# A change to a kernel

A Trainium2 kernel in Tile for eight cores. Each change is traced through the code before it is run; then its result is given, and at the end why.

## The inputs

From the reference program:

~~~python
D_MODEL = 1024
BATCH = 1
SEQ = 512
DEPTH = 1
MEM_LEN = 256
SSM_WIDTH = 512
SSM_GROUP = 16
SSM_GROUPS = SSM_WIDTH // SSM_GROUP
SSM_STATE = 64
SSM_DT_MIN = 1e-3
SSM_DT_MAX = 1e-1
SSM_EIG_CLIP = -1e-4
N_HEADS = 16
N_KV_HEADS = 4
HEAD_DIM = 64
GQA_GROUP = N_HEADS // N_KV_HEADS
CMP_BLOCK = 32
CMP_STRIDE = 16
CMP_HIDDEN = 256
SLC_BLOCK = 64
SLC_TOP_N = 8
WINDOW = 512
Q_BLOCK = 64
SEL_BIG = 1e9
X_HEADS = 4
X_HEAD_DIM = D_MODEL // X_HEADS
D_FF = 256 * ((8 * D_MODEL + 3 * 256 - 1) // (3 * 256))
DEEPNORM_ALPHA = (2.0 * DEPTH) ** 0.25
DEEPNORM_BETA = (8.0 * DEPTH) ** -0.25
LN_EPS = 1e-5
Q_WIDTH = N_HEADS * HEAD_DIM
KV_WIDTH = 2 * N_KV_HEADS * HEAD_DIM
IN_SPLITS = (SSM_WIDTH, Q_WIDTH, KV_WIDTH, KV_WIDTH, KV_WIDTH, 3 * N_HEADS, 2 * D_MODEL)
IN_WIDTH = sum(IN_SPLITS)
kernel_name = "hybrid_s5_nsa_deepnorm_layer"
~~~

## The kernel

This version passes the check below. Parts that the changes do not touch are left out, as marked.

~~~python
import contextlib
import math
import numpy as np
import ml_dtypes
from concourse import mybir, bass
BF = mybir.dt.bfloat16
F32 = mybir.dt.float32
ACT = mybir.ActivationFunctionType
ALU = mybir.AluOpType
AX = mybir.AxisListType.X
G8 = [list(range(8))]
AXES = ("core_a", "core_b", "hbm")
ALPHA = 2.0 ** 0.25
EPS = 1e-5
NEG = -1e30
MAGIC = 12582912.0
GC = 0.7978845608028654
def input_shard_spec():
    return {
        "x": (None, AXES, None),
        "ssm_a_re": (None, AXES, None),
        "ssm_a_im": (None, AXES, None),
# ... lines 23 to 30 left out
def _hilo(v):
    hi = np.float32(v).astype(ml_dtypes.bfloat16).astype(np.float32)
    lo = (np.float32(v) - hi).astype(ml_dtypes.bfloat16).astype(np.float32)
    return hi, lo
def _pack(cols, dt):
    off, arr, o = {}, [], 0
    for k, v in cols.items():
        off[k] = (o, v.shape[1])
        arr.append(v)
        o += v.shape[1]
    return np.concatenate(arr, 1).astype(dt), off
def _tables():
# ... lines 43 to 47 left out
    for nm, s in (("a8", 8 * ALPHA), ("a1", ALPHA)):
# ... lines 49 to 55 left out
    end = n[None, None, :] * 16 + 31
# ... lines 57 to 59 left out
    f["eps1"] = np.tile(np.array([[0.0, EPS]], np.float32), (128, 1))
    f["eps64"] = np.tile(np.array([[0.0, 64 * EPS]], np.float32), (128, 1))
# ... lines 62 to 79 left out
def kernel(tc, ins, outs):
# ... lines 81 to 87 left out
    kr_d = nc.inline_tensor(kr_np, "tab_kr")
    kc_d = nc.inline_tensor(kc_np, "tab_kc")
    V, S, P, T, SY = nc.vector, nc.scalar, nc.gpsimd, nc.tensor, nc.sync
    SYNC = mybir.DependencyInfo(mybir.DependencyClass.Sync, mybir.DependencyReason.DATA)
    with (
        tc.tile_pool(name="sb", bufs=1) as sb,
        tc.tile_pool(name="wk", bufs=2) as wk,
        tc.tile_pool(name="ps", bufs=4, space=bass.MemoryType.PSUM) as ps,
    ):
        def bank(name, tag="bank", bufs=4):
            return ps.tile([128, 512], F32, tag=tag, name=name, bufs=bufs)
        def bankb(name, tag="bank", bufs=4):
            return ps.tile([128, 1024], BF, tag=tag, name=name, bufs=bufs)
        phase = contextlib.ExitStack()
        early = phase.enter_context(tc.tile_pool(name="early", bufs=1))
        ew = phase.enter_context(tc.tile_pool(name="ew", bufs=2))
        def sbt(shape, dt, name):
            return sb.tile(shape, dt, name=name)
        def et(shape, dt, name, **kw):
            return early.tile(shape, dt, name=name, **kw)
        def bcast(o, i, pattern, kind):
            with tc.collective(replica_groups=G8, shared_outs=[o], sems=1) as cc:
                (r,) = cc.sems
                inc = cc.remote_dma_broadcast_einops(o, i, remote_sem=r, **{kind: pattern})
                cc.wait_inc(r, inc, acquire=[o])
        def ld(o, i, after=None, eng=None):
            d = (eng or SY).dma_start(out=o, in_=i)
            if after is not None:
                tc.add_manual_dep(d.ins, after.ins.name, SYNC, reason="load order")
            return d
        pid = SY.partition_id()
        kvh = pid // 2
        par = pid % 2
        xs = sbt([128, 512], BF, "xs")
        ld(xs[0:64, :], ins["x"][0, :, 0:512])
# ... lines 123 to 127 left out
        c2 = sbt([128, c2_np.shape[1]], BF, "c2")
        def cbm(k):
            if k in c1o:
                return c1[:, c1o[k][0]:c1o[k][0] + 128]
            return c2[:, c2o[k][0]:c2o[k][0] + 128]
        def cfm(k):
            o, n = fo[k]
            return cf[:, o:o + n]
        ident = cbm("ident")
# ... lines 137 to 139 left out
        w_in = ins["w_in"][0].rearrange("(k p) c -> p k c", p=128)
# ... lines 141 to 143 left out
        for j, nm in enumerate(("ssm_a_re", "ssm_a_im")):
# ... lines 145 to 151 left out
        ka = et([68, 2, 512], BF, "ka")
# ... lines 153 to 161 left out
        for j, base in enumerate((2048, 2560)):
            ld(wv[:, :, j * 64:j * 64 + 64], w_in[:, :, bass.ds(base + 256 + kvh * 64, 64)])
        ld(wv[:, :, 128:134], w_in[:, :, bass.ds(3072 + pid * 6, 6)])
        qa = et([68, 2, 512], BF, "qa")
        ld(qa[64:68], q_d[bass.ds(pid, 1)].rearrange("o r h t -> (o r) h t"))
        for j in range(2):
            ld(sC[:, j], ins[("ssm_c_re", "ssm_c_im")[j]][0].rearrange("g c n -> (g c) n"))
        def ln_norm(src, eps, o):
            n = o.name
            st = wk.tile([128, 6], F32, tag="ln_st", name="st_" + n)
            V.bn_stats(out=st[:], in_=src)
            mv = wk.tile([128, 2], F32, tag="ln_mv", name="mv_" + n)
            V.bn_aggr(out=mv[:], in_=st[:])
            V.scalar_tensor_tensor(out=mv[:, 1:2], in0=mv[:, 0:1], scalar=mv[:, 0:1], in1=mv[:, 1:2], op0=ALU.mult, op1=ALU.add)
            pp = bank("lnp_" + n)
            T.matmul(pp[:, 0:2], lhsT=cfm("pair"), rhs=mv[:], start=True, stop=True)
            ms = wk.tile([128, 2], F32, tag="ln_ms", name="ms_" + n)
            V.tensor_tensor(out=ms[:], in0=pp[:, 0:2], in1=cfm(eps), op=ALU.add)
            var = wk.tile([128, 1], F32, tag="ln_var", name="var_" + n)
            V.scalar_tensor_tensor(out=var[:], in0=ms[:, 0:1], scalar=ms[:, 0:1], in1=ms[:, 1:2], op0=ALU.mult, op1=ALU.subtract, reverse1=True)
            rs = wk.tile([128, 1], F32, tag="ln_rs", name="rs_" + n)
            P.tensor_tensor(out=rs[:], in0=var[:], in1=cfm("nhalf"), op=ALU.pow)
            for c in range(2):
                V.tensor_scalar(out=o[:, c * 256:c * 256 + 256], in0=src[:, c * 256:c * 256 + 256], scalar1=ms[:, 0:1], scalar2=rs[:],
                                op0=ALU.subtract, op1=ALU.mult)
        def ln_to_T(src, eps, gv, bv, o, nm):
            hn = wk.tile([128, 512], BF, tag="ln_hn", name="hn_" + nm)
            ln_norm(src, eps, hn[:])
            last = []
            for c in range(2):
                pt = bankb(f"lnt{c}_" + nm)
                for j2 in range(2):
                    j = c * 2 + j2
                    T.transpose(pt[:, j2 * 128:j2 * 128 + 128], hn[:, j * 128:j * 128 + 128], ident)
                for j2 in range(2):
                    j = c * 2 + j2
                    V.tensor_scalar(out=o[:, j, :], in0=pt[:, j2 * 128:j2 * 128 + 64], scalar1=gv[:, j:j + 1], scalar2=bv[:, j:j + 1],
                                    op0=ALU.mult, op1=ALU.add)
                    a = S.activation(o[:, 4 + j, :], pt[:, j2 * 128 + 64:j2 * 128 + 128], ACT.Identity, scale=gv[:, 4 + j:5 + j], bias=bv[:, 4 + j:5 + j])
            return a
        pve = bankb("vecE")
        T.transpose(pve[:, 0:16], vre[:], ident[0:16, 0:16])
        veE = sbt([128, 16], F32, "veE")
        V.tensor_copy(out=veE[:], in_=pve[:, 0:16])
        hT0 = sbt([128, 8, 64], BF, "hT0")
        go = ln_to_T(xs[:], "eps1", veE[:, 0:8], veE[:, 8:16], hT0[:], "e")
        hA = et([128, 8, 512], BF, "hA")
        bcast(hA[:], hT0[:], "R p k t -> S p k (R t)", "repeat")
# ... lines 210 to 213 left out
        vrow = sbt([40, 128], BF, "vrow")
        vo = {}
        r0 = 0
        for nm in ("ln1_g", "ln1_b", "ln2_g", "ln2_b"):
# ... lines 218 to 228 left out
        pos_nat = et([64, 64], BF, "pos_nat")
# ... lines 230 to 240 left out
        for j in range(2):
            ld(wxk[:, j], w_xkv[:, :, bass.ds(j * 1024 + kvh * 256, 256)], go)
        wxq = et([128, 8, 256], BF, "wxq")
        ld(wxq[:], ins["xattn_w_q"][0].rearrange("(k p) c -> p k c", p=128)[:, :, bass.ds(kvh * 256, 256)], go)
        wxo = et([128, 2, 1024], BF, "wxo")
        for j in range(2):
            ld(wxo[:, j, :], ins["xattn_w_o"][0, bass.ds(kvh * 256 + j * 128, 128), :], go)
        wm = et([128, 8, 2, 128], BF, "wm")
        for j in range(2):
            ld(wm[:, :, j, :], w_in[:, :, bass.ds(3120 + j * 1024 + pid * 128, 128)], go)
        def loadw(nm, kt, n, parts, after):
            t = sbt([128, kt, n], BF, "w_" + nm)
            src = ins[nm][0].rearrange("(k p) c -> p k c", p=128)
            st = kt // parts
            for i in range(parts):
                ld(t[:, i * st:(i + 1) * st, :], src[:, i * st:(i + 1) * st, :], after)
            return t
        wglu = loadw("ssm_w_glu", 4, 512, 1, go)
        wso = loadw("ssm_w_out", 4, 1024, 2, go)
        wno = loadw("nsa_w_out", 8, 1024, 4, go)
        wo = loadw("w_out", 8, 1024, 4, go)
        pt_ = bank("tpos", tag="py", bufs=1)
        T.matmul(pt_[:], lhsT=cbm("ones")[64:66, :], rhs=ka[64:66, 0, :], start=True, stop=True)
        dt_ = et([128, 2], F32, "dt_")
        d_ = S.activation(dt_[:], ldt[:], ACT.Exp)
        tc.add_manual_dep(d_.ins, go.ins.name, SYNC, reason="after the first norm")
        lre = et([128, 2], F32, "lre")
        V.tensor_scalar(out=lre[:], in0=sA[:, 0, :], scalar1=-1e-4, scalar2=None, op0=ALU.min)
        aim = et([128, 2], F32, "aim")
        V.tensor_copy(out=aim[:], in_=sA[:, 1, :])
        xr = et([128, 2], F32, "xr")
        V.tensor_tensor(out=xr[:], in0=lre[:], in1=dt_[:], op=ALU.mult)
# ... lines 273 to 275 left out
        V.tensor_tensor(out=th[:], in0=aim[:], in1=dt_[:], op=ALU.mult)
        kk = et([128, 2], F32, "kk")
        V.tensor_scalar(out=kk[:], in0=th[:], scalar1=1.0 / (2 * math.pi), scalar2=MAGIC, op0=ALU.mult, op1=ALU.add)
        V.tensor_scalar(out=kk[:], in0=kk[:], scalar1=-MAGIC, scalar2=None, op0=ALU.add)
        nu = et([128, 2], F32, "nu")
        V.scalar_tensor_tensor(out=nu[:], in0=kk[:], scalar=-6.28125, in1=th[:], op0=ALU.mult, op1=ALU.add)
        V.scalar_tensor_tensor(out=nu[:], in0=kk[:], scalar=-(2 * math.pi - 6.28125), in1=nu[:], op0=ALU.mult, op1=ALU.add)
        V.tensor_scalar(out=nu[:], in0=nu[:], scalar1=1.0 / (2 * math.pi), scalar2=None, op0=ALU.mult)
        sc = et([128, 2, 2, 512], BF, "sc")
        SCL = 6.283185
        for tr in range(2):
            for st in range(2):
                y1 = ew.tile([128, 512], F32, tag="ssm_tmp", name=f"twy{tr}{st}", bufs=4)
                S.activation(y1[:], pt_[:], ACT.Identity, scale=nu[:, st:st + 1], bias=cfm("quarter") if tr else 0.0)
                k1 = ew.tile([128, 512], F32, tag="ssm_tmp", name=f"twk{tr}{st}", bufs=4)
                V.tensor_scalar(out=k1[:], in0=y1[:], scalar1=MAGIC, scalar2=-MAGIC, op0=ALU.add, op1=ALU.add)
                V.tensor_tensor(out=y1[:], in0=y1[:], in1=k1[:], op=ALU.subtract)
                S.activation(sc[:, tr, st, :], y1[:], ACT.Sin, scale=SCL)
        s1 = et([128, 2], F32, "s1")
        S.activation(s1[:], nu[:], ACT.Sin, scale=SCL)
        sh = et([128, 2], F32, "sh")
        S.activation(sh[:], nu[:], ACT.Sin, scale=SCL / 2)
        f_ = et([128, 2, 2], F32, "f_")
        nr = et([128, 2], F32, "nr")
# ... lines 300 to 303 left out
        V.tensor_tensor(out=t0[:], in0=sh[:], in1=sh[:], op=ALU.mult)
        V.scalar_tensor_tensor(out=t0[:], in0=t0[:], scalar=-2.0, in1=mag[:], op0=ALU.mult, op1=ALU.mult)
        V.scalar_tensor_tensor(out=nr[:], in0=mag[:], scalar=-1.0, in1=t0[:], op0=ALU.add, op1=ALU.add)
        V.tensor_tensor(out=li[:], in0=mag[:], in1=s1[:], op=ALU.mult)
        V.tensor_tensor(out=t0[:], in0=lre[:], in1=lre[:], op=ALU.mult)
        V.tensor_tensor(out=t1[:], in0=aim[:], in1=aim[:], op=ALU.mult)
        V.tensor_tensor(out=dn[:], in0=t0[:], in1=t1[:], op=ALU.add)
        V.reciprocal(out=dn[:], in_=dn[:])
        V.tensor_tensor(out=t0[:], in0=nr[:], in1=lre[:], op=ALU.mult)
        V.tensor_tensor(out=t1[:], in0=li[:], in1=aim[:], op=ALU.mult)
        V.tensor_tensor(out=t0[:], in0=t0[:], in1=t1[:], op=ALU.add)
        V.tensor_tensor(out=f_[:, 0], in0=t0[:], in1=dn[:], op=ALU.mult)
        V.tensor_tensor(out=t0[:], in0=li[:], in1=lre[:], op=ALU.mult)
        V.tensor_tensor(out=t1[:], in0=nr[:], in1=aim[:], op=ALU.mult)
        V.tensor_tensor(out=t0[:], in0=t0[:], in1=t1[:], op=ALU.subtract)
        V.tensor_tensor(out=f_[:, 1], in0=t0[:], in1=dn[:], op=ALU.mult)
        def proj(w, m, name, **kw):
            p = bank(name, **kw)
            for k in range(8):
                T.matmul(p[0:m, :], lhsT=w(k), rhs=hA[:, k, :], start=k == 0, stop=k == 7)
            return p
        pq = proj(lambda k: wq[:, k, :], 128, "pq")
        S.activation(qa[0:64, 0, :], pq[0:64, :], ACT.Copy, scale=0.125)
        V.tensor_scalar(out=qa[0:64, 1, :], in0=pq[64:128, :], scalar1=0.125, scalar2=None, op0=ALU.mult)
        pk = proj(lambda k: wkk[:, k, :], 128, "pk")
        S.copy(ka[0:64, 0, :], pk[0:64, :])
        V.tensor_copy(out=ka[0:64, 1, :], in_=pk[64:128, :])
        pu = proj(lambda k: wu[:, k, :], 64, "pu")
        uT = et([64, 512], BF, "uT")
        S.copy(uT[:], pu[0:64, :])
        bbT = et([64, 2, 2, 128], BF, "bbT")
        fr = f_[:, 0].unsqueeze(2).to_broadcast([128, 2, 16])
# ... lines 336 to 349 left out
        V.tensor_copy(out=bbT[:].rearrange("p a b c -> p (a b c)"), in_=pB[0:64, 0:512])
# ... lines 351 to 353 left out
        for ri in range(2):
            ck = et([64, 4, 64], BF, f"cblk_{ri}")
            cdep = V.tensor_tensor(out=ck[:], in0=sC[:, ri, :].unsqueeze(1).to_broadcast([64, 4, 64]),
                            in1=indC.unsqueeze(2).to_broadcast([64, 4, 64]), op=ALU.mult)
            tc.add_manual_dep(cdep.ins, go.ins.name, SYNC, reason="after the first norm")
            for st in range(2):
                T.transpose(pC[:, (ri * 2 + st) * 64:(ri * 2 + st) * 64 + 64],
                            ck[:, 2 * st:2 * st + 2, :].rearrange("p g n -> p (g n)"), ident[0:64, 0:64])
        V.tensor_copy(out=cT[:, 0].rearrange("p s c -> p (s c)"), in_=pC[:, 0:128])
        V.tensor_scalar(out=cT[:, 1:3].rearrange("p a s c -> p (a s c)"), in0=pC[:, 0:256], scalar1=-1.0, scalar2=None, op0=ALU.mult)
        va = et([128, 4, 2, 65], BF, "va")
        P.memset(va[:, :, :, 64:65], 0.5)
# ... lines 366 to 370 left out
        g2T = et([64, 512], BF, "g2T")
        g2r = sbt([64, 8, 64], BF, "g2r")
# ... lines 373 to 388 left out
        def ssm_gen():
            for ri in range(2):
                for st in range(2):
                    pb = bank(f"pbu{ri}{st}")
                    T.matmul(pb[:], lhsT=bbT[:, ri, st, :], rhs=uT[:], start=True, stop=True)
                    S.copy(bu[:, ri, st, :], pb[:])
            yield
            tmps = []
            for o in range(2):
                a1 = ew.tile([128, 2, 512], BF, tag="ssm_tmp", name=f"ssmt{o}a", bufs=4)
                a2 = ew.tile([128, 2, 512], BF, tag="ssm_tmp", name=f"ssmt{o}b", bufs=4)
                V.tensor_tensor(out=a1[:], in0=bu[:, o], in1=sc[:, 1], op=ALU.mult)
                (V, P)[o].tensor_tensor(out=a2[:], in0=bu[:, 1 - o], in1=sc[:, 0], op=ALU.mult)
                tmps.append((a1, a2))
            yield
            prs = []
            plan = [(0, 1, 0), (0, 0, 2), (1, 0, 1), (1, 1, 2)]
            for o in range(2):
                a1, a2 = tmps[o]
                V.tensor_tensor(out=gg[:, o], in0=a1[:], in1=a2[:], op=ALU.add if o == 0 else ALU.subtract)
                for st in range(2):
                    V.tensor_tensor_scan(out=gs[:, o, st, :], data0=mag[:, st:st + 1].to_broadcast([128, 512]), data1=gg[:, o, st, :],
                                         initial=0.0, op0=ALU.mult, op1=ALU.add)
                    if st == 0:
                        yield
                for i in range(2 * o, 2 * o + 2):
                    ri, tr, cv = plan[i]
                    pr = ew.tile([128, 2, 512], BF, tag="ssm_tmp", name=f"ssmp{i}", bufs=4)
                    (P, P, V, V)[i].tensor_tensor(out=pr[:], in0=gs[:, ri], in1=sc[:, tr], op=ALU.mult)
                    prs.append(pr)
                yield
            yield
            py = bank("py", tag="py", bufs=1)
            for i, (ri, tr, cv) in enumerate(plan):
                for st in range(2):
                    T.matmul(py[0:64, :], lhsT=cT[:, cv, st, :], rhs=prs[i][:, st, :], start=(i == 0 and st == 0), stop=(i == 3 and st == 1))
            yield
            yx = et([64, 512], F32, "yx")
            sDf = et([64, 1], F32, "sDf")
            V.tensor_copy(out=sDf[:], in_=sD[:])
            V.scalar_tensor_tensor(out=yx[:], in0=uT[:], scalar=sDf[:], in1=py[0:64, :], op0=ALU.mult, op1=ALU.add)
            gq = et([64, 512], F32, "gq")
            S.activation(gq[:], yx[:], ACT.Square)
            S.activation(gq[:], gq[:], ACT.Identity, scale=0.044715, bias=1.0)
            V.tensor_tensor(out=gq[:], in0=gq[:], in1=yx[:], op=ALU.mult)
            S.activation(gq[:], gq[:], ACT.Tanh, scale=GC)
            V.scalar_tensor_tensor(out=g2T[:], in0=gq[:], scalar=1.0, in1=yx[:], op0=ALU.add, op1=ALU.mult)
            bcast(g2r[:], g2T[:], "R p (S t) -> S p R t", "rearrange")
            yield
        vecs = sbt([128, 40], F32, "vecs")
        hb = sbt([128, 4], F32, "hbglu")
        def cmp_gen():
            pvv = bankb("vecT", tag="py", bufs=1)
            T.transpose(pvv[:, 0:40], vrow[:], ident[0:40, 0:40])
            T.transpose(pvv[0:64, 64:128], pos_nat[:], ident[0:64, 0:64])
            V.tensor_copy(out=vecs[:], in_=pvv[:, 0:40])
            V.tensor_scalar(out=hb[:], in0=vecs[:, 32:36], scalar1=0.5, scalar2=None, op0=ALU.mult)
            V.tensor_copy(out=posT[0:64, :], in_=pvv[0:64, 64:96])
            V.tensor_copy(out=posT[64:128, :], in_=pvv[0:64, 96:128])
            pc = proj(lambda k: wc[:, k, :], 128, "pc")
            xc = et([128, 32, 32], BF, "xc")
            pcv = pc[:].rearrange("p (n s) -> p s n", s=16)
# ... lines 451 to 513 left out
            V.tensor_tensor(out=cfc[:], in0=rlc[:], in1=tzv[:, :, :, 0], op=ALU.mult)
            poc = bank("poc")
            for qt in range(4):
                T.matmul(poc[:, qt * 128:qt * 128 + 128], lhsT=pct[:, qt * 128:qt * 128 + 128], rhs=vcb[:], start=True, stop=True)
            yield
            V.tensor_tensor(out=ocs[:], in0=poc[:].rearrange("p (q h d) -> p q h d", q=4, h=2),
                            in1=cfc[:].unsqueeze(3).to_broadcast([128, 4, 2, 64]), op=ALU.mult)
            yield
        kvA = sbt([128, 8, 2, 1024], BF, "kvA")
        fold_out = []
        def fold_gen():
            memT = et([128, 8, 128], BF, "memT")
            pmt = bankb("pmt")
            for k in range(8):
                T.transpose(pmt[:, k * 128:k * 128 + 128], mem[:, k * 128:k * 128 + 128], ident)
            S.copy(memT[:].rearrange("p k m -> p (k m)"), pmt[:])
            yield
            pkv = bank("pkv")
            for j in range(2):
                for d in range(2):
                    for k in range(8):
                        T.matmul(pkv[:, (j * 2 + d) * 128:(j * 2 + d) * 128 + 128], lhsT=wxk[:, j, k, d * 128:d * 128 + 128], rhs=memT[:, k, :],
                                 start=k == 0, stop=k == 7)
            kvT = et([128, 2, 2, 128], BF, "kvT")
            S.activation(kvT[:, 0].rearrange("p a b -> p (a b)"), pkv[:, 0:256], ACT.Copy, scale=1.0 / 16)
            S.copy(kvT[:, 1].rearrange("p a b -> p (a b)"), pkv[:, 256:512])
            yield
            wqT = et([128, 2, 8, 128], BF, "wqT", tag="sh1")
            for d in range(2):
                pw = bankb(f"pwq{d}")
                for k in range(8):
                    T.transpose(pw[:, k * 128:k * 128 + 128], wxq[:, k, d * 128:d * 128 + 128], ident)
                S.copy(wqT[:, d].rearrange("p k m -> p (k m)"), pw[:])
                yield
            ab = et([128, 2, 1024], BF, "ab", tag="sh2")
            for c in range(2):
                pa = bank(f"pfa{c}")
                for k in range(4):
                    for d in range(2):
                        T.matmul(pa[:, k * 128:k * 128 + 128], lhsT=wqT[:, d, c * 4 + k, :], rhs=kvT[:, 0, d, :], start=d == 0, stop=d == 1)
                S.copy(ab[:, 0, c * 512:c * 512 + 512], pa[:])
                yield
            for c in range(2):
                pb = bank(f"pfb{c}")
                for d in range(2):
                    T.matmul(pb[:], lhsT=kvT[:, 1, d, :], rhs=wxo[:, d, c * 512:c * 512 + 512], start=d == 0, stop=d == 1)
                S.copy(ab[:, 1, c * 512:c * 512 + 512], pb[:])
            fold_out.append(ab)
            yield
        tmr = sbt([128, 8, 2, 64], BF, "tmr")
        def mixg_gen():
            tm = et([128, 2, 512], BF, "tm")
            for j in range(2):
                pm = proj(lambda k: wm[:, k, j, :], 128, f"pm{j}")
                S.activation(tm[:, j, :], pm[:], ACT.Tanh, scale=0.5)
                yield
            bcast(tmr[:], tm[:], "R p j (S t) -> S p R j t", "rearrange")
            yield
        m1 = sbt([128, 8, 64], BF, "m1")
        def glu_gen():
            gT2 = et([128, 4, 64], BF, "gT2")
            g2v = g2r[:].rearrange("p (k e) t -> p k e t", e=2)
            V.tensor_copy(out=gT2[0:64], in_=g2v[:, :, 0, :])
            S.copy(gT2[64:128], g2v[:, :, 1, :])
            pg = bank("pglu", tag="py", bufs=1)
            for ct in range(4):
                for kt in range(4):
                    T.matmul(pg[:, ct * 64:ct * 64 + 64], lhsT=wglu[:, kt, ct * 128:ct * 128 + 128], rhs=gT2[:, kt, :], start=kt == 0, stop=kt == 3)
            tg = et([128, 4, 64], BF, "tg")
            for ct in range(4):
                S.activation(tg[:, ct, :], pg[:, ct * 64:ct * 64 + 64], ACT.Tanh, bias=hb[:, ct:ct + 1], scale=0.25)
            y4 = et([128, 4, 64], BF, "y4")
            V.scalar_tensor_tensor(out=y4[:], in0=tg[:], scalar=1.0, in1=gT2[:], op0=ALU.add, op1=ALU.mult)
            yield
            pys = bank("pys", tag="py", bufs=1)
            for ct in range(8):
                for kt in range(4):
                    T.matmul(pys[:, ct * 64:ct * 64 + 64], lhsT=wso[:, kt, ct * 128:ct * 128 + 128], rhs=y4[:, kt, :], start=kt == 0, stop=kt == 3)
            yield
            V.scalar_tensor_tensor(out=m1[:], in0=tmr[:, :, 0, :], scalar=1.0, in1=pys[:].rearrange("p (k t) -> p k t", k=8), op0=ALU.add, op1=ALU.mult)
            yield
        oT = et([128, 512], BF, "oT")
        pos_t = {}
        pend = []
        def att_a(grp):
# ... lines 599 to 608 left out
            nm = ew.tile([128, 4], F32, tag="nm", name="nm" + nm_, bufs=3)
            V.tensor_reduce(out=nm[:, 0:nu], in_=p1[:, 0:nu * n].rearrange("p (u n) -> p u n", u=nu), axis=AX, op=ALU.max, negate=True)
            dg = ew.tile([128, 4, 128], BF, tag="dg", name="dg" + nm_, bufs=3)
# ... lines 612 to 614 left out
        def att_b(grp, dg):
# ... lines 616 to 629 left out
            pt = ew.tile([128, 512], BF, tag="pt", name="pt" + nm_, bufs=3)
            S.activation(pt[:, 0:nu * n], p2[:, 0:nu * n], ACT.Exp)
            return pt
        def att_c(grp, pt):
            qt, units = grp
            n = (qt + 1) * 128
            qs = slice(qt * 128, qt * 128 + 128)
            if units[0] == 0:
                pos_t[qt] = bank(f"po{qt}", tag="po", bufs=2)
            po = pos_t[qt]
            for i, un in enumerate(units):
                for kt in range(qt + 1):
                    T.matmul(po[:, un * 65:un * 65 + 65], lhsT=pt[:, i * n + kt * 128:i * n + kt * 128 + 128], rhs=va[:, kt, un // 2, :],
                             start=kt == 0, stop=kt == qt)
            if units[-1] != 3:
                return
            pov = po[:, 0:260].rearrange("p (k h d) -> p k h d", k=2, h=2)
            rl = ew.tile([128, 2, 2], F32, tag="rl", name=f"rl{qt}")
            V.reciprocal(out=rl[:], in_=pov[:, :, :, 64])
            V.tensor_tensor(out=rl[:], in0=rl[:], in1=tzv[:, qt, :, 1:3].rearrange("p h z -> p z h"), op=ALU.mult)
            os_ = ew.tile([128, 2, 2, 64], BF, tag="os", name=f"os{qt}", bufs=3)
            V.tensor_tensor(out=os_[:], in0=pov[:, :, :, 0:64], in1=rl[:].unsqueeze(3).to_broadcast([128, 2, 2, 64]), op=ALU.mult)
            pend.append((qt, os_))
        def att_d():
            qt, os_ = pend.pop(0)
            qs = slice(qt * 128, qt * 128 + 128)
            for kd in range(2):
                T.matmul(pot[:, qs], lhsT=os_[:, kd].rearrange("p h d -> p (h d)"), rhs=ident, start=po_first[0], stop=False, skip_group_check=True)
                po_first[0] = False
        groups = [(0, [0, 1, 2, 3]), (1, [0, 1]), (1, [2, 3])] + [(qt, [u]) for qt in (2, 3) for u in range(4)]
        ssm, cmpb, fold, mixg, glu = ssm_gen(), cmp_gen(), fold_gen(), mixg_gen(), glu_gen()
        def step(g):
            return next(g, "end") != "end"
        step(ssm)
        dgs, pts = {}, {}
        N = len(groups)
        for i in range(N + 2):
            if i < N:
                dgs[i] = att_a(groups[i])
            if i == 0:
                v_proj()
            step(ssm)
            if 0 <= i - 1 < N:
                pts[i - 1] = att_b(groups[i - 1], dgs[i - 1])
            if pend:
                att_d()
            if i >= 2:
                step(cmpb)
            if i >= 5:
                step(fold)
            if i >= 10:
                step(mixg)
            if i >= 11:
                step(glu)
            if 0 <= i - 2 < N:
                att_c(groups[i - 2], pts[i - 2])
        for g in (ssm, cmpb, mixg, fold, glu):
            while step(g):
                pass
        att_d()
        for qt in range(4):
            T.matmul(pot[:, qt * 128:qt * 128 + 128], lhsT=ocs[:, qt].rearrange("p h d -> p (h d)"), rhs=ident, start=False, stop=True, skip_group_check=True)
        oc = S.copy(oT[:], pot[:])
        oTr = sbt([128, 8, 64], BF, "oTr")
        bcast(oTr[:], oT[:], "R p (S t) -> S p R t", "rearrange")
        bcast(kvA[:], fold_out[0][:], "R p j c -> S p R j c", "repeat")
        phase.close()
        late = phase.enter_context(tc.tile_pool(name="late", bufs=1, reuse_waits="tile"))
        def lt(shape, dt, name):
            return late.tile(shape, dt, name=name)
        def resid(p, hT, key):
            first = [True, True]
            for s in ("h", "l"):
                for k in range(8):
                    hf = k // 4
                    T.matmul(p[hf * 64:hf * 64 + 64, (k % 4) * 128:(k % 4) * 128 + 128], lhsT=hT[:, k, :], rhs=cbm(key + s),
                             start=first[hf], stop=False, skip_group_check=True)
                    first[hf] = False
        def tokproj(p, aT, w):
            for k in range(8):
                for hf in range(2):
                    T.matmul(p[hf * 64:hf * 64 + 64, :], lhsT=aT(k), rhs=w(k, hf),
                             start=False, stop=k == 7, skip_group_check=True)
        def gvec(nm):
            return vecs[:, vo[nm]:vo[nm] + 8]
        pr1 = bank("pr1", tag="one", bufs=1)
        resid(pr1, hT0, "a8")
        mx = lt([128, 8, 64], BF, "mx")
        m2 = lt([128, 8, 64], BF, "m2")
        for c in range(2):
            pyn = bank(f"pyn{c}")
            for c4 in range(4):
                ct = c * 4 + c4
                for kt in range(8):
                    T.matmul(pyn[:, c4 * 64:c4 * 64 + 64], lhsT=wno[:, kt, ct * 128:ct * 128 + 128], rhs=oTr[:, kt, :], start=kt == 0, stop=kt == 7)
            hs = slice(c * 4, c * 4 + 4)
            V.scalar_tensor_tensor(out=m2[:, hs], in0=tmr[:, hs, 1, :], scalar=1.0, in1=pyn[:, 0:256].rearrange("p (k t) -> p k t", k=4), op0=ALU.add, op1=ALU.mult)
            V.tensor_tensor(out=mx[:, hs], in0=m1[:, hs], in1=m2[:, hs], op=ALU.add)
        tokproj(pr1, lambda k: mx[:, k, :], lambda k, hf: wo[:, k, hf * 512:hf * 512 + 512])
        h1T = lt([128, 8, 64], BF, "h1T")
        h1o = ln_to_T(pr1[:], "eps64", gvec("ln1_g"), gvec("ln1_b"), h1T[:], "1")
        wf = lt([128, 8, 2, 352], BF, "wf")
        w_f = ins["ffn_w_in"][0].rearrange("(k p) c -> p k c", p=128)
        for j in range(2):
            for i in range(2):
                ld(wf[:, i * 4:i * 4 + 4, j, :], w_f[:, i * 4:i * 4 + 4, bass.ds(j * 2816 + pid * 352, 352)], h1o)
        w2 = lt([128, 3, 1024], BF, "w2")
        ld(w2[:, 0:2, :], ins["ffn_w_out"][0, 0:256, :].rearrange("(k p) c -> p k c", p=128), h1o)
        ld(w2[0:96, 2, :], ins["ffn_w_out"][0, 256:352, :], h1o)
        g3 = lt([128, 2, 512], BF, "g3")
        for j, nm in enumerate(("ln3_g", "ln3_b")):
            for hf in range(2):
                ld(g3[hf * 64:hf * 64 + 64, j, :], ins[nm][0, hf * 512:hf * 512 + 512].partition_broadcast(64), h1o)
        pxs = bank("pxs")
        for k in range(8):
            for hf in range(2):
                T.matmul(pxs[hf * 64:hf * 64 + 64, :], lhsT=h1T[:, k, :], rhs=kvA[:, 4 * hf:4 * hf + 4, 0, k * 128:k * 128 + 128],
                         start=k == 0, stop=k == 7)
        pr2 = bank("pr2", tag="one", bufs=1)
        resid(pr2, h1T, "a1")
        xm = lt([128, 2], F32, "xm")
        V.tensor_reduce(out=xm[:], in_=pxs[:].rearrange("p (h m) -> p h m", h=2), axis=AX, op=ALU.max, negate=True)
        xp = lt([128, 2, 256], BF, "xp")
        xl = lt([128, 2], F32, "xl")
# ... lines 754 to 756 left out
        for hl in range(2):
            S.activation(xp[:, hl, :], pxs[:, hl * 256:hl * 256 + 256], ACT.Exp, bias=xm[:, hl:hl + 1], accum_out=xl[:, hl:hl + 1])
            V.reciprocal(out=xr2[:, hl:hl + 1], in_=xl[:, hl:hl + 1])
            V.tensor_scalar(out=xp[:, hl, :], in0=xp[:, hl, :], scalar1=xr2[:, hl:hl + 1], scalar2=None, op0=ALU.mult)
            for m in range(2):
                T.transpose(pxt[:, (hl * 2 + m) * 128:(hl * 2 + m) * 128 + 128], xp[:, hl, m * 128:m * 128 + 128], ident)
            V.tensor_copy(out=xpT[:, hl].rearrange("p b c d -> p (b c d)"), in_=pxt[:, hl * 256:hl * 256 + 256])
        order = [hf * 4 + hl * 2 + m for hl in range(2) for m in range(2) for hf in range(2)]
        tokproj(pr2, lambda k: xpT[:, order[k] // 2 % 2, order[k] % 2, order[k] // 4, :],
                lambda k, oh: kvA[:, order[k], 1, oh * 512:oh * 512 + 512])
        h2T = lt([128, 8, 64], BF, "h2T")
        ln_to_T(pr2[:], "eps1", gvec("ln2_g"), gvec("ln2_b"), h2T[:], "2")
        h2A = lt([128, 8, 512], BF, "h2A")
        bcast(h2A[:], h2T[:], "R p k t -> S p k (R t)", "repeat")
        pr3 = bank("pr3", tag="one", bufs=1)
        resid(pr3, h2T, "a1")
        act = lt([128, 3, 512], BF, "act")
        for ft in range(3):
            sz = 128 if ft < 2 else 96
            pgu = []
            for j in range(2):
                p = bank(f"pf{ft}{j}")
                for k in range(8):
                    T.matmul(p[0:sz, :], lhsT=wf[:, k, j, ft * 128:ft * 128 + sz], rhs=h2A[:, k, :], start=k == 0, stop=k == 7)
# ... lines 781 to 785 left out
        with tc.collective(replica_groups=G8, shared_outs=[y[:] for y in yrs], sems=4) as cc:
            sems = cc.sems
            incs = []
            def land(piece):
                cc.wait_inc(sems[piece], incs[piece], acquire=[yrs[piece][:]])
                for c2_ in range(2):
                    ct = piece * 2 + c2_
                    hf = ct // 4
                    for r in range(8):
                        T.matmul(pr3[hf * 64:hf * 64 + 64, (ct % 4) * 128:(ct % 4) * 128 + 128], lhsT=yrs[piece][:, r, c2_, :], rhs=ident,
                                 start=False, stop=r == 7, skip_group_check=True)
            for piece in range(4):
                yT = lt([128, 2, 512], BF, f"yT{piece}")
                for c2_ in range(2):
# ... lines 800 to 806 left out
                    else:
                        V.tensor_copy(out=yT[:, c2_, :], in_=p[:])
                incs.append(cc.remote_dma_broadcast_einops(yrs[piece][:], yT[:], remote_sem=sems[piece], rearrange="R p c (S t) -> S p R c t"))
                if piece >= 1:
                    land(piece - 1)
            land(3)
        on = lt([128, 512], F32, "on")
        ln_norm(pr3[:], "eps1", on[:])
        ob = lt([128, 2, 256], BF, "ob")
        oAs = [lt([128, 8, 256], BF, f"oA{c}") for c in range(2)]
        with tc.collective(replica_groups=G8, shared_outs=[o[:] for o in oAs], sems=2) as cc:
            sems = cc.sems
            incs = []
            for c in range(2):
                cs = slice(c * 256, c * 256 + 256)
                V.tensor_tensor(out=on[:, cs], in0=on[:, cs], in1=g3[:, 0, cs], op=ALU.mult)
                V.tensor_tensor(out=ob[:, c, :], in0=on[:, cs], in1=g3[:, 1, cs], op=ALU.add)
                incs.append(cc.remote_dma_broadcast_einops(oAs[c][:], ob[:, c, :], remote_sem=sems[c], repeat="R p c -> S p R c"))
            for c in range(2):
                cc.wait_inc(sems[c], incs[c], acquire=[oAs[c][:]])
        for c in range(2):
            for hf in range(2):
                ld(out[0, :, hf * 512 + c * 256:hf * 512 + c * 256 + 256].rearrange("(r t) c -> t r c", t=64), oAs[c][hf * 64:hf * 64 + 64, :, :],
                   eng=(SY, S)[hf])
        phase.close()
~~~

## The check

Each version is built for the chip and then run in the instruction-level simulator with its race detector on. The run must end, and the outputs must be finite and agree with the reference within bounds. A version can fail by a data race, a semaphore race, a deadlock, NaN or inf, wrong values, a read of memory that it has not written, or a refusal by the build. The simulator fills memory that was never written with NaN and refuses most reads of bytes that still belong to an earlier tile. Tile gives a tile its slot at its first write; tiles of one tag take their slots in the order in which the code first writes them, while other ready work may be reordered; a deadlock over slots is found when the kernel is built. The race detector takes semaphore waits and drains, with what follows from them, as order. Queue order serves between TensorE's matmuls and transposes, except in the row-tile case below; on another engine it does not order a compute instruction's write after an earlier compute instruction's read, whatever the distance. It also counts as data races, when nothing orders them, two engines on one PSUM bank and 32-partition quadrant, reads included; two matmuls from different row tiles of one tiling mode into one bank and quadrant; and two Pool instructions in which different Q7 cores both read or both write the same 16 partitions, the cores being counted from each operand's start partition. A wait on an engine's compute instruction covers its earlier compute instructions. Most reads of SBUF or PSUM bytes last written under another tensor's name are refused, padding included.

## Change 1, to the kernel above

~~~diff
--- before.py
+++ after.py
@@ -88,6 +88,7 @@
     kr_d = nc.inline_tensor(kr_np, "tab_kr")
     kc_d = nc.inline_tensor(kc_np, "tab_kc")
     V, S, P, T, SY = nc.vector, nc.scalar, nc.gpsimd, nc.tensor, nc.sync
+    NOSYNC = mybir.DependencyInfo(mybir.DependencyClass.NoSync, mybir.DependencyReason.DATA)
     SYNC = mybir.DependencyInfo(mybir.DependencyClass.Sync, mybir.DependencyReason.DATA)
     with (
         tc.tile_pool(name="sb", bufs=1) as sb,
@@ -99,6 +100,7 @@
         def bankb(name, tag="bank", bufs=4):
             return ps.tile([128, 1024], BF, tag=tag, name=name, bufs=bufs)
         phase = contextlib.ExitStack()
+        phase2 = contextlib.ExitStack()
         early = phase.enter_context(tc.tile_pool(name="early", bufs=1))
         ew = phase.enter_context(tc.tile_pool(name="ew", bufs=2))
         def sbt(shape, dt, name):
@@ -110,6 +112,8 @@
                 (r,) = cc.sems
                 inc = cc.remote_dma_broadcast_einops(o, i, remote_sem=r, **{kind: pattern})
                 cc.wait_inc(r, inc, acquire=[o])
+        def behind(later, earlier):
+            tc.add_manual_dep(later.ins, earlier.ins.name, NOSYNC, reason="issue order")
         def ld(o, i, after=None, eng=None):
             d = (eng or SY).dma_start(out=o, in_=i)
             if after is not None:
@@ -167,7 +171,11 @@
         for j in range(2):
             ld(sC[:, j], ins[("ssm_c_re", "ssm_c_im")[j]][0].rearrange("g c n -> (g c) n"))
         def ln_norm(src, eps, o):
-            n = o.name
+            ms, rs = ln_stats(src, eps, o.name)
+            for c in range(2):
+                V.tensor_scalar(out=o[:, c * 256:c * 256 + 256], in0=src[:, c * 256:c * 256 + 256], scalar1=ms[:, 0:1], scalar2=rs[:],
+                                op0=ALU.subtract, op1=ALU.mult)
+        def ln_stats(src, eps, n):
             st = wk.tile([128, 6], F32, tag="ln_st", name="st_" + n)
             V.bn_stats(out=st[:], in_=src)
             mv = wk.tile([128, 2], F32, tag="ln_mv", name="mv_" + n)
@@ -181,22 +189,28 @@
             V.scalar_tensor_tensor(out=var[:], in0=ms[:, 0:1], scalar=ms[:, 0:1], in1=ms[:, 1:2], op0=ALU.mult, op1=ALU.subtract, reverse1=True)
             rs = wk.tile([128, 1], F32, tag="ln_rs", name="rs_" + n)
             P.tensor_tensor(out=rs[:], in0=var[:], in1=cfm("nhalf"), op=ALU.pow)
-            for c in range(2):
-                V.tensor_scalar(out=o[:, c * 256:c * 256 + 256], in0=src[:, c * 256:c * 256 + 256], scalar1=ms[:, 0:1], scalar2=rs[:],
-                                op0=ALU.subtract, op1=ALU.mult)
+            return ms, rs
+        ln_last = [None]
+        def warm(n, after):
+            pd = bank("warm", tag="py", bufs=1)
+            for _ in range(n):
+                behind(T.matmul(pd[:], lhsT=ident, rhs=xs[:], start=True, stop=True), after)
         def ln_to_T(src, eps, gv, bv, o, nm):
             hn = wk.tile([128, 512], BF, tag="ln_hn", name="hn_" + nm)
             ln_norm(src, eps, hn[:])
-            last = []
             for c in range(2):
                 pt = bankb(f"lnt{c}_" + nm)
                 for j2 in range(2):
                     j = c * 2 + j2
-                    T.transpose(pt[:, j2 * 128:j2 * 128 + 128], hn[:, j * 128:j * 128 + 128], ident)
+                    ln_last[0] = T.transpose(pt[:, j2 * 128:j2 * 128 + 128], hn[:, j * 128:j * 128 + 128], ident)
                 for j2 in range(2):
                     j = c * 2 + j2
                     V.tensor_scalar(out=o[:, j, :], in0=pt[:, j2 * 128:j2 * 128 + 64], scalar1=gv[:, j:j + 1], scalar2=bv[:, j:j + 1],
                                     op0=ALU.mult, op1=ALU.add)
+                    if j == 1:
+                        V.tensor_scalar(out=o[:, 4 + j, :], in0=pt[:, j2 * 128 + 64:j2 * 128 + 128], scalar1=gv[:, 4 + j:5 + j], scalar2=bv[:, 4 + j:5 + j],
+                                        op0=ALU.mult, op1=ALU.add)
+                        continue
                     a = S.activation(o[:, 4 + j, :], pt[:, j2 * 128 + 64:j2 * 128 + 128], ACT.Identity, scale=gv[:, 4 + j:5 + j], bias=bv[:, 4 + j:5 + j])
             return a
         pve = bankb("vecE")
@@ -245,9 +259,8 @@
         wxo = et([128, 2, 1024], BF, "wxo")
         for j in range(2):
             ld(wxo[:, j, :], ins["xattn_w_o"][0, bass.ds(kvh * 256 + j * 128, 128), :], go)
-        wm = et([128, 8, 2, 128], BF, "wm")
-        for j in range(2):
-            ld(wm[:, :, j, :], w_in[:, :, bass.ds(3120 + j * 1024 + pid * 128, 128)], go)
+        wm = et([128, 8, 256], BF, "wm")
+        ld(wm[:], w_in[:, :, bass.ds(3120 + pid * 256, 256)], go)
         def loadw(nm, kt, n, parts, after):
             t = sbt([128, kt, n], BF, "w_" + nm)
             src = ins[nm][0].rearrange("(k p) c -> p k c", p=128)
@@ -259,8 +272,9 @@
         wso = loadw("ssm_w_out", 4, 1024, 2, go)
         wno = loadw("nsa_w_out", 8, 1024, 4, go)
         wo = loadw("w_out", 8, 1024, 4, go)
-        pt_ = bank("tpos", tag="py", bufs=1)
-        T.matmul(pt_[:], lhsT=cbm("ones")[64:66, :], rhs=ka[64:66, 0, :], start=True, stop=True)
+        pt_ = bank("tpos")
+        tpos = T.matmul(pt_[:], lhsT=cbm("ones")[64:66, :], rhs=ka[64:66, 0, :], start=True, stop=True)
+        behind(tpos, ln_last[0])
         dt_ = et([128, 2], F32, "dt_")
         d_ = S.activation(dt_[:], ldt[:], ACT.Exp)
         tc.add_manual_dep(d_.ins, go.ins.name, SYNC, reason="after the first norm")
@@ -280,7 +294,7 @@
         nu = et([128, 2], F32, "nu")
         V.scalar_tensor_tensor(out=nu[:], in0=kk[:], scalar=-6.28125, in1=th[:], op0=ALU.mult, op1=ALU.add)
         V.scalar_tensor_tensor(out=nu[:], in0=kk[:], scalar=-(2 * math.pi - 6.28125), in1=nu[:], op0=ALU.mult, op1=ALU.add)
-        V.tensor_scalar(out=nu[:], in0=nu[:], scalar1=1.0 / (2 * math.pi), scalar2=None, op0=ALU.mult)
+        nu_last = V.tensor_scalar(out=nu[:], in0=nu[:], scalar1=1.0 / (2 * math.pi), scalar2=None, op0=ALU.mult)
         sc = et([128, 2, 2, 512], BF, "sc")
         SCL = 6.283185
         for tr in range(2):
@@ -290,7 +304,7 @@
                 k1 = ew.tile([128, 512], F32, tag="ssm_tmp", name=f"twk{tr}{st}", bufs=4)
                 V.tensor_scalar(out=k1[:], in0=y1[:], scalar1=MAGIC, scalar2=-MAGIC, op0=ALU.add, op1=ALU.add)
                 V.tensor_tensor(out=y1[:], in0=y1[:], in1=k1[:], op=ALU.subtract)
-                S.activation(sc[:, tr, st, :], y1[:], ACT.Sin, scale=SCL)
+                sh_i = S.activation(sc[:, tr, st, :], y1[:], ACT.Sin, scale=SCL)
         s1 = et([128, 2], F32, "s1")
         S.activation(s1[:], nu[:], ACT.Sin, scale=SCL)
         sh = et([128, 2], F32, "sh")
@@ -317,10 +331,14 @@
         V.tensor_tensor(out=t1[:], in0=nr[:], in1=aim[:], op=ALU.mult)
         V.tensor_tensor(out=t0[:], in0=t0[:], in1=t1[:], op=ALU.subtract)
         V.tensor_tensor(out=f_[:, 1], in0=t0[:], in1=dn[:], op=ALU.mult)
+        junk = et([128, 2], F32, "junk")
+        behind(S.activation(junk[:], nu[:], ACT.Exp, scale=0.0), sh_i)
+        warm(12, ln_last[0])
+        proj_last = [None]
         def proj(w, m, name, **kw):
             p = bank(name, **kw)
             for k in range(8):
-                T.matmul(p[0:m, :], lhsT=w(k), rhs=hA[:, k, :], start=k == 0, stop=k == 7)
+                proj_last[0] = T.matmul(p[0:m, :], lhsT=w(k), rhs=hA[:, k, :], start=k == 0, stop=k == 7)
             return p
         pq = proj(lambda k: wq[:, k, :], 128, "pq")
         S.activation(qa[0:64, 0, :], pq[0:64, :], ACT.Copy, scale=0.125)
@@ -329,6 +347,7 @@
         S.copy(ka[0:64, 0, :], pk[0:64, :])
         V.tensor_copy(out=ka[0:64, 1, :], in_=pk[64:128, :])
         pu = proj(lambda k: wu[:, k, :], 64, "pu")
+        first_proj = proj_last[0]
         uT = et([64, 512], BF, "uT")
         S.copy(uT[:], pu[0:64, :])
         bbT = et([64, 2, 2, 128], BF, "bbT")
@@ -355,7 +374,7 @@
             ck = et([64, 4, 64], BF, f"cblk_{ri}")
             cdep = V.tensor_tensor(out=ck[:], in0=sC[:, ri, :].unsqueeze(1).to_broadcast([64, 4, 64]),
                             in1=indC.unsqueeze(2).to_broadcast([64, 4, 64]), op=ALU.mult)
-            tc.add_manual_dep(cdep.ins, go.ins.name, SYNC, reason="after the first norm")
+            behind(cdep, nu_last)
             for st in range(2):
                 T.transpose(pC[:, (ri * 2 + st) * 64:(ri * 2 + st) * 64 + 64],
                             ck[:, 2 * st:2 * st + 2, :].rearrange("p g n -> p (g n)"), ident[0:64, 0:64])
@@ -433,14 +452,16 @@
             V.tensor_tensor(out=gq[:], in0=gq[:], in1=yx[:], op=ALU.mult)
             S.activation(gq[:], gq[:], ACT.Tanh, scale=GC)
             V.scalar_tensor_tensor(out=g2T[:], in0=gq[:], scalar=1.0, in1=yx[:], op0=ALU.add, op1=ALU.mult)
-            bcast(g2r[:], g2T[:], "R p (S t) -> S p R t", "rearrange")
+            send("g", g2T[:])
+            yield
+            land("g")
             yield
         vecs = sbt([128, 40], F32, "vecs")
         hb = sbt([128, 4], F32, "hbglu")
         def cmp_gen():
             pvv = bankb("vecT", tag="py", bufs=1)
-            T.transpose(pvv[:, 0:40], vrow[:], ident[0:40, 0:40])
-            T.transpose(pvv[0:64, 64:128], pos_nat[:], ident[0:64, 0:64])
+            behind(T.transpose(pvv[:, 0:40], vrow[:], ident[0:40, 0:40]), first_proj)
+            behind(T.transpose(pvv[0:64, 64:128], pos_nat[:], ident[0:64, 0:64]), first_proj)
             V.tensor_copy(out=vecs[:], in_=pvv[:, 0:40])
             V.tensor_scalar(out=hb[:], in0=vecs[:, 32:36], scalar1=0.5, scalar2=None, op0=ALU.mult)
             V.tensor_copy(out=posT[0:64, :], in_=pvv[0:64, 64:96])
@@ -519,7 +540,7 @@
             V.tensor_tensor(out=ocs[:], in0=poc[:].rearrange("p (q h d) -> p q h d", q=4, h=2),
                             in1=cfc[:].unsqueeze(3).to_broadcast([128, 4, 2, 64]), op=ALU.mult)
             yield
-        kvA = sbt([128, 8, 2, 1024], BF, "kvA")
+        kvA = [sbt([128, 8, 1024], BF, f"kvA{j}") for j in range(2)]
         fold_out = []
         def fold_gen():
             memT = et([128, 8, 128], BF, "memT")
@@ -553,6 +574,7 @@
                         T.matmul(pa[:, k * 128:k * 128 + 128], lhsT=wqT[:, d, c * 4 + k, :], rhs=kvT[:, 0, d, :], start=d == 0, stop=d == 1)
                 S.copy(ab[:, 0, c * 512:c * 512 + 512], pa[:])
                 yield
+            send("A", ab[:, 0, :])
             for c in range(2):
                 pb = bank(f"pfb{c}")
                 for d in range(2):
@@ -564,10 +586,10 @@
         def mixg_gen():
             tm = et([128, 2, 512], BF, "tm")
             for j in range(2):
-                pm = proj(lambda k: wm[:, k, j, :], 128, f"pm{j}")
+                pm = proj(lambda k: wm[:, k, j * 128:j * 128 + 128], 128, f"pm{j}")
                 S.activation(tm[:, j, :], pm[:], ACT.Tanh, scale=0.5)
                 yield
-            bcast(tmr[:], tm[:], "R p j (S t) -> S p R j t", "rearrange")
+            send("tm", tm[:])
             yield
         m1 = sbt([128, 8, 64], BF, "m1")
         def glu_gen():
@@ -590,7 +612,7 @@
                 for kt in range(4):
                     T.matmul(pys[:, ct * 64:ct * 64 + 64], lhsT=wso[:, kt, ct * 128:ct * 128 + 128], rhs=y4[:, kt, :], start=kt == 0, stop=kt == 3)
             yield
-            V.scalar_tensor_tensor(out=m1[:], in0=tmr[:, :, 0, :], scalar=1.0, in1=pys[:].rearrange("p (k t) -> p k t", k=8), op0=ALU.add, op1=ALU.mult)
+            V.scalar_tensor_tensor(out=m1[:], in0=tmr[:, 0:4].rearrange("p r j t -> p (r j) t"), scalar=1.0, in1=pys[:].rearrange("p (k t) -> p k t", k=8), op0=ALU.add, op1=ALU.mult)
             yield
         oT = et([128, 512], BF, "oT")
         pos_t = {}
@@ -657,6 +679,18 @@
                 T.matmul(pot[:, qs], lhsT=os_[:, kd].rearrange("p h d -> p (h d)"), rhs=ident, start=po_first[0], stop=False, skip_group_check=True)
                 po_first[0] = False
         groups = [(0, [0, 1, 2, 3]), (1, [0, 1]), (1, [2, 3])] + [(qt, [u]) for qt in (2, 3) for u in range(4)]
+        oTr = sbt([128, 8, 64], BF, "oTr")
+        dst = {"g": g2r, "tm": tmr, "oT": oTr, "A": kvA[0], "B": kvA[1]}
+        pat = {"g": ("rearrange", "R p (S t) -> S p R t"), "tm": ("rearrange", "R p j (S t) -> S p R j t"),
+               "oT": ("rearrange", "R p (S t) -> S p R t"), "A": ("repeat", "R p c -> S p R c"), "B": ("repeat", "R p c -> S p R c")}
+        ex = phase2.enter_context(tc.collective(replica_groups=G8, shared_outs=[v[:] for v in dst.values()], sems=5))
+        sem = dict(zip(dst, ex.sems))
+        incs = {}
+        def send(nm, src):
+            kind, p = pat[nm]
+            incs[nm] = ex.remote_dma_broadcast_einops(dst[nm][:], src, remote_sem=sem[nm], **{kind: p})
+        def land(nm):
+            ex.wait_inc(sem[nm], incs[nm], acquire=[dst[nm][:]])
         ssm, cmpb, fold, mixg, glu = ssm_gen(), cmp_gen(), fold_gen(), mixg_gen(), glu_gen()
         def step(g):
             return next(g, "end") != "end"
@@ -675,11 +709,11 @@
                 att_d()
             if i >= 2:
                 step(cmpb)
-            if i >= 5:
+            if i >= 3:
                 step(fold)
+            if i >= 7:
+                step(mixg)
             if i >= 10:
-                step(mixg)
-            if i >= 11:
                 step(glu)
             if 0 <= i - 2 < N:
                 att_c(groups[i - 2], pts[i - 2])
@@ -690,9 +724,11 @@
         for qt in range(4):
             T.matmul(pot[:, qt * 128:qt * 128 + 128], lhsT=ocs[:, qt].rearrange("p h d -> p (h d)"), rhs=ident, start=False, stop=True, skip_group_check=True)
         oc = S.copy(oT[:], pot[:])
-        oTr = sbt([128, 8, 64], BF, "oTr")
-        bcast(oTr[:], oT[:], "R p (S t) -> S p R t", "rearrange")
-        bcast(kvA[:], fold_out[0][:], "R p j c -> S p R j c", "repeat")
+        send("oT", oT[:])
+        land("tm")
+        land("oT")
+        land("A")
+        send("B", fold_out[0][:, 1, :])
         phase.close()
         late = phase.enter_context(tc.tile_pool(name="late", bufs=1, reuse_waits="tile"))
         def lt(shape, dt, name):
@@ -723,7 +759,7 @@
                 for kt in range(8):
                     T.matmul(pyn[:, c4 * 64:c4 * 64 + 64], lhsT=wno[:, kt, ct * 128:ct * 128 + 128], rhs=oTr[:, kt, :], start=kt == 0, stop=kt == 7)
             hs = slice(c * 4, c * 4 + 4)
-            V.scalar_tensor_tensor(out=m2[:, hs], in0=tmr[:, hs, 1, :], scalar=1.0, in1=pyn[:, 0:256].rearrange("p (k t) -> p k t", k=4), op0=ALU.add, op1=ALU.mult)
+            V.scalar_tensor_tensor(out=m2[:, hs], in0=tmr[:, 4 + 2 * c:6 + 2 * c].rearrange("p r j t -> p (r j) t"), scalar=1.0, in1=pyn[:, 0:256].rearrange("p (k t) -> p k t", k=4), op0=ALU.add, op1=ALU.mult)
             V.tensor_tensor(out=mx[:, hs], in0=m1[:, hs], in1=m2[:, hs], op=ALU.add)
         tokproj(pr1, lambda k: mx[:, k, :], lambda k, hf: wo[:, k, hf * 512:hf * 512 + 512])
         h1T = lt([128, 8, 64], BF, "h1T")
@@ -740,10 +776,12 @@
         for j, nm in enumerate(("ln3_g", "ln3_b")):
             for hf in range(2):
                 ld(g3[hf * 64:hf * 64 + 64, j, :], ins[nm][0, hf * 512:hf * 512 + 512].partition_broadcast(64), h1o)
+        land("B")
+        phase2.close()
         pxs = bank("pxs")
         for k in range(8):
             for hf in range(2):
-                T.matmul(pxs[hf * 64:hf * 64 + 64, :], lhsT=h1T[:, k, :], rhs=kvA[:, 4 * hf:4 * hf + 4, 0, k * 128:k * 128 + 128],
+                T.matmul(pxs[hf * 64:hf * 64 + 64, :], lhsT=h1T[:, k, :], rhs=kvA[0][:, 4 * hf:4 * hf + 4, k * 128:k * 128 + 128],
                          start=k == 0, stop=k == 7)
         pr2 = bank("pr2", tag="one", bufs=1)
         resid(pr2, h1T, "a1")
@@ -763,13 +801,14 @@
             V.tensor_copy(out=xpT[:, hl].rearrange("p b c d -> p (b c d)"), in_=pxt[:, hl * 256:hl * 256 + 256])
         order = [hf * 4 + hl * 2 + m for hl in range(2) for m in range(2) for hf in range(2)]
         tokproj(pr2, lambda k: xpT[:, order[k] // 2 % 2, order[k] % 2, order[k] // 4, :],
-                lambda k, oh: kvA[:, order[k], 1, oh * 512:oh * 512 + 512])
+                lambda k, oh: kvA[1][:, order[k], oh * 512:oh * 512 + 512])
         h2T = lt([128, 8, 64], BF, "h2T")
         ln_to_T(pr2[:], "eps1", gvec("ln2_g"), gvec("ln2_b"), h2T[:], "2")
         h2A = lt([128, 8, 512], BF, "h2A")
         bcast(h2A[:], h2T[:], "R p k t -> S p k (R t)", "repeat")
         pr3 = bank("pr3", tag="one", bufs=1)
         resid(pr3, h2T, "a1")
+        warm(10, ln_last[0])
         act = lt([128, 3, 512], BF, "act")
         for ft in range(3):
             sz = 128 if ft < 2 else 96
@@ -811,16 +850,16 @@
                     land(piece - 1)
             land(3)
         on = lt([128, 512], F32, "on")
-        ln_norm(pr3[:], "eps1", on[:])
         ob = lt([128, 2, 256], BF, "ob")
         oAs = [lt([128, 8, 256], BF, f"oA{c}") for c in range(2)]
+        ms, rs = ln_stats(pr3[:], "eps1", "on")
+        V.scalar_tensor_tensor(out=on[:], in0=pr3[:], scalar=ms[:, 0:1], in1=g3[:, 0, :], op0=ALU.subtract, op1=ALU.mult)
         with tc.collective(replica_groups=G8, shared_outs=[o[:] for o in oAs], sems=2) as cc:
             sems = cc.sems
             incs = []
             for c in range(2):
                 cs = slice(c * 256, c * 256 + 256)
-                V.tensor_tensor(out=on[:, cs], in0=on[:, cs], in1=g3[:, 0, cs], op=ALU.mult)
-                V.tensor_tensor(out=ob[:, c, :], in0=on[:, cs], in1=g3[:, 1, cs], op=ALU.add)
+                V.scalar_tensor_tensor(out=ob[:, c, :], in0=on[:, cs], scalar=rs[:], in1=g3[:, 1, cs], op0=ALU.mult, op1=ALU.add)
                 incs.append(cc.remote_dma_broadcast_einops(oAs[c][:], ob[:, c, :], remote_sem=sems[c], repeat="R p c -> S p R c"))
             for c in range(2):
                 cc.wait_inc(sems[c], incs[c], acquire=[oAs[c][:]])
~~~

### Trace

1. The diff, hunk by hunk:
 - `NOSYNC`, `phase2` and `behind`: issue-order edges and a second ExitStack.
 - `ln_norm` split into `ln_stats` plus two scalings; `warm` added (PSUM tag `py`, bufs 1); `ln_last` records the last transpose.
 - `ln_to_T`: for `j == 1` the second half moves from S to V.
 - `wm` becomes `[128, 8, 256]`, one load from column `3120 + pid * 256`.
 - `tpos` moves from tag `py` to tag `bank` and gets an edge.
 - `nu_last`, `sh_i`, `junk`, `warm(12)`, `proj_last`, `first_proj`; `cdep` and `vecT` edges.
 - `g`, `tm`, `oT`, and the halves of `kvA` move from `bcast` to `send`/`land` in one collective with 5 semaphores.
 - `kvA` split in two; `m1`, `m2`, `pxs` and `tokproj` reindexed.
 - fold starts at i=3, mixg at 7, glu at 10.
 - `land("tm")`, `land("oT")`, `land("A")`, `send("B")` after the loop; `land("B")` and `phase2.close()` before `pxs`.
 - `warm(10)`; the final norm is fused.

2. The norm split. `ln_stats` returns `ms, rs` from the `wk` tiles, and the two scalings follow with the same operands. In the last norm, `on = (pr3 - mean) * g3[:,0]`, then `ob = on * rs + g3[:,1]`. This equals `((x - m) * rs) * g + b` apart from rounding. `pr3` is the only PSUM tensor input, within the Trainium skill's PSUM limit of one per VectorE instruction; `ms` and `rs` are `[128,1]` F32 scalars. This closes on the arithmetic.

3. `ln_to_T`. For c=0, j2=1, j=1, V writes `o[:, 5, :]` from `pt[:, 192:256]` and then `continue`. Indices j=0, 2, 3 still use S, so `a` is set and the returned one is from j=3. V and S read the same bank, which is a collision if simultaneous, but Tile tracks two engines on a bank within one tensor and serializes them. All eight slices of `o` are written.

4. Is any manual edge circular? `tpos`, `warm` and `vecT` are TensorE instructions placed behind earlier TensorE ones. `junk` is on S behind the S instruction `sh_i`, and `cdep` is on V behind V's `nu_last`. Each earlier instruction stands earlier in the code, so none points forward. Removing the SYNC from `cdep` removes a schedule constraint only; its data comes from `sC` and `indC`, which Tile tracks. `junk` is exp(0 * nu) = 1, `nu` being written before it.

5. PSUM tags. `bank` 4, `py` 1, `po` 2 and `one` 1 make 8 banks, as before. In the printed lines the `py` order is now warm, vecT (first cmp step, i=2), py (ssm), pglu, pys, warm. All 12 warm matmuls are on TensorE with `start=True`, reading `ident` and `xs`, and the next user writes from the same queue. The second warm waits for the V read of `pys`. `tpos` is read by four `Identity` activations and then released, with `pq` and others after it in `bank` order; none of those activations needs a later bank tile.

6. Mix columns. Core r now holds mix columns 256r to 256r+255. `tmr[:, r, j]` is therefore column block 2r+j of 16. Gate 0 is blocks 0 to 7, r=0..3, and `tmr[:, 0:4]` flattened as `(r j)` gives k=0..7 for `m1`. Gate 1 for c=0 is r=4,5 (k=0..3) and for c=1 r=6,7 (k=4..7), matching `4 + 2 * c:6 + 2 * c`. The values close if the bytes are there.

7. `kvA`: `A` sends `ab[:, 0, :]` to `[128, 8, 1024]` and `B` sends `ab[:, 1, :]`. `pxs` reads `kvA[0]` after `land("A")`, and `tokproj` reads `kvA[1]` after `land("B")`. `oTr` is first read by `pyn`, after `land("oT")`. `phase.close()` comes after `send("B")`, and `ab`'s reuse has the local send as an accessor. Which other tiles carry tags `sh1` and `sh2` is in left-out code, so the effect of the earlier fold on those slots cannot be traced.

8. Name rebinding. The later `def land(piece)` and `incs = []` rebind names in `kernel`, but every `land(nm)` and `send` call is executed before that, since `land("B")` precedes the FFN collective. No collision follows.

9. `g`: ssm steps by hand. The call before the loop stops after `bu`; i=0 does tmps; i=1 the first scan; i=2 the second scan and products; i=3 and i=4 do o=1; i=5 is the bare yield; i=6 the `py` matmuls; i=7 gelu and `send("g")`; i=8 `land("g")`. glu's first step is at i=10 and reads `g2r` after that landing. This one closes.

10. `tm`: is every read of `tmr` behind its landing? `groups` has 1 + 2 + 8 = 11 entries, so i runs 0 to 12. mixg: i=7 `pm0`, i=8 `pm1`, i=9 `send("tm", tm[:])`. The old `bcast` ended with `cc.wait_inc(r, inc, acquire=[o])` at this very place; the new line has only the send.

 glu: i=10 runs up to `y4`, i=11 runs `pys`, i=12 runs `V.scalar_tensor_tensor(out=m1[:], in0=tmr[:, 0:4]...`. Even if that step were left to the drain loop `for g in (ssm, cmpb, mixg, fold, glu)`, it would still come before `send("oT", oT[:])` and `land("tm")`. So the code order is send at i=9, read of `tmr` at i=12, and the wait on `sem["tm"]` after the loop.

11. Could something else order that read? `tmr` is filled by eight cores' remote DMAs. Only `ex.wait_inc(sem["tm"], ..., acquire=[tmr])` ties a local instruction to the peers' arrivals, and Tile can attach only instructions that come after it. The read's other inputs are `pys`, from `g2r`, whose landing at i=8 precedes the tm send in every core's code and so says nothing about tm writes. Completion of the local send would cover the core's own outgoing data, not the seven peers' writes. The Trainium skill's DMA page states that the ordering available is the completion semaphore's full increment. Nothing else on V waits for it. The `m2` read comes after `land("tm")` and is ordered.

12. What shows first? The V read of `tmr[:, 0:4]` and the peers' DMA writes to those bytes are unordered on every schedule. By time, the send at i=9 has attention groups and the GLU matmuls before the read, so data may well be there and the values right; the detector still counts it. If data is late, the read finds unwritten bytes, which the simulator fills with NaN. A build-time refusal of a read before acquire is not shown by printed lines.

13. Weighing. Everything else traced closes, apart from the `sh1`/`sh2` order, which is unseen. The certain fault is `m1` reading `tmr` before `land("tm")`. The forecast is a data race between the remote writes into `tmr` and VectorE's read for `m1`, with a read of unwritten memory as the next most likely form.

Verdict before the run: it fails with a data race (chance of passing: 6 in 100).

### Result

The version failed with a data race.

~~~text
concourse.bass_interp.WorkerRaceCondition: Worker process crashed during simulation: 1 (exit code 1), 2 (exit code 1), 3 (exit code 1), 4 (exit code 1), 5 (exit code 1), 6 (exit code 1), 7 (exit code 1), 8 (exit code 1)
Worker 1 raised bass_rust.RaceCondition: Multi-core race on tmr_412: prior op issued by core 0, current op issued by core 0 (detected on core 0)
READ(tmr_412) without proper synchronization with prior op WRITE(tmr_412) that updates collective_2_88 to 2, but this READ only waited on collective_2_88 >= 0.
Prior Instruction I-1086 :  PL RemoteDMABroadcastHostgenTriggerAnt wait:S[Activation_88]>=55 out=[dt.bfloat16@tmr_412_set:[[1024, 128], [1, 1024]]] in=[dt.bfloat16@tm_977_set:[[1024, 128], [1, 1024]]] contiguous_bytes=128 remote_sem=103 remote_sem_name=collective_2_88 local_sem_update=SyncUpdate(sync_type='semaphore', id=130, ant_name='DMAHOSTGEN1_88', update_mode='sem-add-imm', update_value=16, update_reg=None) src_stride_d=128 src_stride_i=262144 src_stride_j=1024 dst_stride_s=256 dst_stride_i=262144 dst_stride_j=128 dim_i=128 dim_j=2 dst_shared=False cce=0 cce_dtype=0 replica_group_size=8 p [cut]
Current Instruction I-1191 : DVE TensorScalarPtr wait:S[DMAHOSTGEN1_88]>=32 out=[dt.bfloat16@m1_413_set:[[512, 128], [1, 512]]] in=[dt.bfloat16@tmr_412_set:[[1024, 128], [1, 512]], 1, dt.float32@pys_1154_set:[[512, 128], [1, 512]]] op0=AluOpType.add reverse0=False op1=AluOpType.mult reverse1=False apply_transpose=False is_tensor_scalar_addr=False is_scalar_tensor_tensor=True is_tensor_tensor_scan=False negate_second_output=False  update:S[DVE_88]++1 layer=timed_kernel
Prior Instruction Traceback:
File "kernel.py", line 715, in kernel
step(mixg)
File "kernel.py", line 696, in step
return next(g, "end") != "end"
File "kernel.py", line 592, in mixg_gen
send("tm", tm[:])
File "kernel.py", line 691, in send
incs[nm] = ex.remote_dma_broadcast_einops(dst[nm
~~~

## Trying a fix

Step 10 found it. I-1191 is the `m1` read of `tmr_412`; I-1086 is `send("tm", tm[:])`, raising `collective_2_88` to 2 of 16. The read waited for >= 0. Its DMAHOSTGEN1 wait covers no arrivals. The announcement must precede the read and occur only once, so it moves beside the send.

~~~diff
--- before.py
+++ after.py
@@ -591,4 +591,5 @@
                 yield
             send("tm", tm[:])
+            land("tm")
             yield
         m1 = sbt([128, 8, 64], BF, "m1")
@@ -726,5 +727,4 @@
         oc = S.copy(oT[:], pot[:])
         send("oT", oT[:])
-        land("tm")
         land("oT")
         land("A")
~~~

The `m1` read at i=12 now follows the announcement made at i=9, so it waits for all 16 counts, and `m2` stays covered. The wait occupies no engine by itself, and no core's `tm` send depends on its `m1`, so no circular wait arises. The other four landings precede their reads. What remains is a fault hidden behind the first one, in the long collective across `phase.close()`, the `sh1` and `sh2` slots or the warm matmuls. Chance of passing: 82 in 100.

The patched version passed the check.

The run confirms that announcing the landing beside the send closes the race and hides no second fault there; the patched version was not run on a chip. It cures the fault with no more order than one semaphore allows: `m1` reads `tmr[:, 0:4]` but waits for all eight senders. The split send and landing of `tm` is given up in the code's order only, since the landing holds no engine. `land("tm")` just before `m1` in `glu_gen` would also serve.

## Why change 1 failed

The rule that decides is that `cc.wait_inc`, as used here, only declares that a semaphore will gain a count, and of this core's accesses of the buffers in `acquire` only those that come later in the code wait for it. Before the change, `bcast(tmr[:], ...)` ended with that declaration in the same step as the send, so every reader of `tmr` stood behind it.

On a chip the harm is real by the code (not run): `m1` reads slices pushed by cores 0 to 3, and no wait covers peers' pushes; g's landing at i=8 precedes every tm send. The Trainium skill gives the completion semaphore as the available DMA ordering. The named pair is core 0 with itself, which may well have landed.

The trace in hindsight. Steps 10 and 11 decided it, and both hold. The recount agrees: 1 + 2 + 8 = 11 groups, so i runs from 0 to 12; mixg's third step is at i=9 and glu's third at i=12. Step 9's count for `g`, with the landing at i=8, holds too.

The result settles step 12's question in favour of the race report; neither NaN nor a refusal by the build was shown. Step 7 left the effect of the earlier fold on the `sh1` and `sh2` slots open, as it rests on left-out lines. The patched version keeps the earlier fold and passed, so the check found no fault there.

To carry over. When a broadcast whose landing is declared right after its send is split into a send and a later landing, list in generator-step order every read that needs the arriving data and every write that must come after it, and check that each comes after the landing's `acquire`, since accesses placed earlier get no wait.
